# A change to a kernel

A Trainium2 kernel in raw Bass. Each change is traced through the code before it is run; then its result is given, and at the end why.

## The inputs

From the reference program:

~~~python
D_MODEL = 1024
BATCH = 1
SEQ = 1024
DEPTH = 2
DEC_BATCH = 1
DEC_SEQ = 32
PAST_LEN = 2048
CHUNK = 64
HEAD_DIM = 64
A_HEADS = 6
A_KV_HEADS = 2
A_GROUP = A_HEADS // A_KV_HEADS
WINDOW = 128
A_PAST_CHUNKS = WINDOW // CHUNK
B_HEADS = 5
B_PAST_CHUNKS = 8
B_REACH = B_PAST_CHUNKS * CHUNK
B_MAX_REL = 256
B_REL_SIZE = B_MAX_REL + CHUNK
C_HEADS = 5
C_QBLOCK = 128
FORGET_BIAS = 3.0
T5_BUCKETS = 32
T5_MAX_DIST = 128
D_FF = 4 * D_MODEL
ALPHA = (2 * DEPTH) ** 0.25
BETA = (8 * DEPTH) ** -0.25
LN_EPS = 1e-5
RMS_EPS = 1e-6
A_Q_W = A_HEADS * HEAD_DIM
A_KV_W = A_KV_HEADS * HEAD_DIM
B_W = B_HEADS * HEAD_DIM
C_W = C_HEADS * HEAD_DIM
IN_SIZES = (A_Q_W, A_KV_W, A_KV_W, B_W, B_W, B_W, C_W, C_W, C_W, C_HEADS)
IN_W = sum(IN_SIZES)
IN_SPLITS = tuple(sum(IN_SIZES[: i + 1]) for i in range(len(IN_SIZES) - 1))
kernel_name = "hybrid_streaming_encoder_step"
_drawn_inputs = setup_inputs
def setup_inputs(seed: int = 0) -> dict:
    key = jax.random.key(seed)
    ks = jax.random.split(key, 32)
    f32 = jnp.float32
    def nrm(k, shape, s=1.0):
        return s * jax.random.normal(k, shape, f32)
    la = min(WINDOW, PAST_LEN)
    lb = min(B_REACH, PAST_LEN)
    return {
        "x_prompt": nrm(ks[0], (BATCH, SEQ, D_MODEL)),
        "x_sample": nrm(ks[1], (DEC_BATCH, DEC_SEQ, D_MODEL)),
        "cache_a_k": nrm(ks[2], (DEPTH, DEC_BATCH, la, A_KV_HEADS, HEAD_DIM)),
        "cache_a_v": nrm(ks[3], (DEPTH, DEC_BATCH, la, A_KV_HEADS, HEAD_DIM)),
        "cache_b_k": nrm(ks[4], (DEPTH, DEC_BATCH, lb, B_HEADS, HEAD_DIM)),
        "cache_b_v": nrm(ks[5], (DEPTH, DEC_BATCH, lb, B_HEADS, HEAD_DIM)),
        "cache_c_k": nrm(ks[6], (DEPTH, DEC_BATCH, PAST_LEN, C_HEADS, HEAD_DIM)),
        "cache_c_v": nrm(ks[7], (DEPTH, DEC_BATCH, PAST_LEN, C_HEADS, HEAD_DIM)),
        "cache_c_lf": jax.nn.log_sigmoid(nrm(ks[8], (DEPTH, DEC_BATCH, PAST_LEN, C_HEADS)) + FORGET_BIAS),
        "c_prompt": nrm(ks[9], (BATCH, D_MODEL)),
        "c_sample": nrm(ks[10], (DEC_BATCH, D_MODEL)),
        "w_ada": nrm(ks[11], (DEPTH, D_MODEL, 6 * D_MODEL), D_MODEL ** -0.5),
        "b_ada": nrm(ks[12], (DEPTH, 6 * D_MODEL), 0.02),
        "w_in": nrm(ks[13], (DEPTH, D_MODEL, IN_W), D_MODEL ** -0.5),
        "a_sink": nrm(ks[14], (DEPTH, A_HEADS), 0.5),
        "t5_table": nrm(ks[15], (T5_BUCKETS, A_HEADS), 0.5),
        "b_rel": nrm(ks[16], (DEPTH, B_HEADS, B_REL_SIZE), 0.5),
        "b_f": FORGET_BIAS + nrm(ks[17], (DEPTH, C_HEADS), 0.5),
        "g_out": 1.0 + nrm(ks[18], (DEPTH, D_MODEL), 0.05),
        "w_out": nrm(ks[19], (DEPTH, D_MODEL, D_MODEL), BETA * D_MODEL ** -0.5),
        "ln1_g": 1.0 + nrm(ks[20], (DEPTH, D_MODEL), 0.05),
        "ln1_b": nrm(ks[21], (DEPTH, D_MODEL), 0.02),
        "w1": nrm(ks[22], (DEPTH, D_MODEL, D_FF), D_MODEL ** -0.5),
        "w2": nrm(ks[23], (DEPTH, D_FF, D_MODEL), BETA * D_FF ** -0.5),
        "ln2_g": 1.0 + nrm(ks[24], (DEPTH, D_MODEL), 0.05),
        "ln2_b": nrm(ks[25], (DEPTH, D_MODEL), 0.02),
    }
def setup_inputs(seed=0):
    import zlib
    import numpy as np
    out = dict(_drawn_inputs(seed))
    spreads = {}
    factors = {'cache_c_lf': 4.447, 'a_sink': 8.0, 'g_out': 3.925}
    for name, (base, spread) in spreads.items():
        noise = np.random.default_rng([zlib.crc32(name.encode()), seed]).standard_normal(out[name].shape)
        drawn = base * np.exp(spread * noise) if base else spread * noise
        out[name] = jnp.asarray(drawn.astype(out[name].dtype))
    for name, factor in factors.items():
        out[name] = (out[name] * factor).astype(out[name].dtype)
    return out
~~~

## The kernel

This version passes the check below. Parts that the changes do not touch are left out, as marked.

~~~python
import math
from contextlib import ExitStack
import numpy as np
import concourse.bass as bass
from concourse import mybir
F32 = mybir.dt.float32
F32R = mybir.dt.float32r
ALU = mybir.AluOpType
ACT = mybir.ActivationFunctionType
AX_X = mybir.AxisListType.X
P = 128
D = 1024
KT = D // P
DEPTH = 2
SEQ, DEC = 1024, 32
PAST = 2048
T = SEQ + DEC
NPT = SEQ // P
NTT = NPT + 1
NB = 352
# ... lines 21 to 23 left out
ALPHA = float((2 * DEPTH) ** 0.25)
LN_EPS, RMS_EPS = 1e-5, 1e-6
QSCALE = HD ** -0.5
MASKED = -1.0e30
IN_CH, OUT_CH = 10, 4
# ... lines 29 to 36 left out
CW = 2048
# ... lines 38 to 41 left out
VW = KT * VC
FROWS, CROWS = NTT * 5, PAST // P * 5
EXT_A, EXT_B = 2 * P + 127, 5 * P + 127
def rows_of(t):
    return P if t < NPT else DEC
def build(nc, io):
# ... lines 48 to 65 left out
    def at(name, off, shape, dt=F32):
        assert sbase + off + size(shape) <= limit, (name, sbase + off + size(shape), limit)
        return nc.alloc_sbuf_tensor_at(name, shape, dt, offset=sbase + off)
    with ExitStack() as ctx:
        def sem(name):
            return ctx.enter_context(nc.semaphore(name))
# ... lines 72 to 76 left out
        ident = keep("ident", [P, P])
        causal = keep("causal", [P, P])
        one = keep("one", [CROWS, 1])
        eps = keep("ln_eps", [P, 1])
# ... lines 81 to 84 left out
        mods = keep("mods", [P, 48, 2])
# ... lines 86 to 93 left out
        mvb = keep("tile_mean_var", [P, NTT, 2])
        rsb = keep("tile_rsqrt", [P, 5, 3 * NTT])
        mx = keep("row_max", [P, 4, 6])
        fig = at("row_figures", pos[0], [P, 7, NTT])
# ... lines 98 to 101 left out
        W0 = pos[0]
        WB = 4 * VW
        raw = [at(f"w_raw{s}", W0 + s * WB, [P, VW]) for s in range(2)]
        w_hi = [at(f"w_hi{s}", W0 + (2 + s) * WB, [P, VW], F32R) for s in range(2)]
        w_lo = [at(f"w_lo{s}", W0 + (4 + s) * WB, [P, VW], F32R) for s in range(2)]
        U0 = W0 + 6 * WB
        Q0 = U0 + 67584
# ... lines 109 to 114 left out
        ada_b = [at(f"w_ada_b{s}", Q0 + 16640 + s * 4096, [P, D]) for s in range(2)]
        ada_prod = [at(f"ada_products{s}", Q0 + 24832 + s * 4096, [P, D]) for s in range(2)]
        ada_v = [at("w_ada_v", Q0, [P, D])]
        ada_junk_v = at("ada_products_v", Q0 + 4096, [P, D])
        row_junk_i = at("row_products_i", Q0 + 86016, [P, D])
        row_junk = at("row_products", W0 + WB, [P, D])
        gate_s = at("gate_sample", W0 + WB + 4096, [DEC, D])
        gate_p = at("gate_prompt", Q0 + 86016, [P, D])
        wo_hi = w_hi + [at(f"w_out_hi{s}", Q0 + 8192 + 16384 * s, [P, CW], F32R) for s in range(2)]
        wo_lo = w_lo + [at(f"w_out_lo{s}", Q0 + 16384 + 16384 * s, [P, CW], F32R) for s in range(2)]
# ... lines 125 to 130 stand in the diff
        KS0 = V0 + (size([P, NTT, VF]) + 31) // 32 * 32
        k_st = at("k_stage", KS0, [P, KVW])
        r_x, r_y, r_o = (at(f"cache_forget_{n}", KS0 + 512 * i, [CROWS, P])
                         for i, n in enumerate("xyo"))
# ... lines 135 to 138 left out
        turned = [at(f"turned_tile{s}", Q0 + 4096 * s, [P, SEQ]) for s in range(2)]
        acc = at("acc_t", Q0 + 7168, [P, KT, T])
        ln_g = at("ln_gain", Q0 + 77824, [P, D])
        ln_b = at("ln_bias", Q0 + 81920, [P, D])
# ... lines 143 to 182 left out
        psum = ctx.enter_context(nc.psum_tensor("psum", [P, 8, 512], F32))
        lin = [psum[:, 0:3, 0:NB], psum[:, 3:6, 0:NB]]
        wide = [psum[:, 2 * i:2 * i + 2, :].rearrange("p a b -> p (a b)") for i in range(4)]
        tr2 = [w.rearrange("p (b c) -> p b c", c=P) for w in wide]
        all_sems = []
        def S(name):
            s = sem(name)
            all_sems.append(s)
            return s
# ... lines 192 to 194 left out
        class Own:
            def __init__(self, eng, own):
                self.eng, self.own, self.count, self.last = eng, own, counts, None
            def did(self, ins, s=None):
                s = self.own if s is None else s
                ins.then_inc(s, 1)
                self.count[id(s)] = self.count.get(id(s), 0) + 1
                self.last = (s, self.count[id(s)])
            def settle(self):
                self.eng.wait_ge(*self.last)
# ... lines 205 to 208 left out
        row_x = [sem(f"x_rows_loaded{t}") for t in range(NTT)]
# ... lines 210 to 226 left out
        def sp_conditions(sp, stage, l, first=0, last=None):
# ... lines 228 to 249 left out
        raw_in = [S("weights_loaded0"), S("weights_loaded1")]
        raw_free, w_ready, w_used, pool_step = S("raw_free"), S("weights_split"), S("split_free"), S("pool_steps")
# ... lines 252 to 296 left out
        def pool_weights(pool, first, count):
            if first < IN_CH:
                for n in range(first, first + count):
                    pool_split(pool, n, n % 2)
            else:
                pairs(pool, first, count, lambda n, s: pool_split(pool, n, s))
# ... lines 303 to 311 left out
        def tile_stats(own, x, t, done=None):
            r, s = rows_of(t), t % 2
            for h in range(2):
                own.did(own.eng.bn_stats(stats[0:r, s, h, :], x[:, 512 * h:512 * h + 512]))
            own.settle()
            own.did(own.eng.bn_aggr(mvb[0:r, t, :], stats[0:r, s, :, :].rearrange("p a b -> p (a b)")), done)
# ... lines 318 to 325 left out
        def refine_tiles(own, w, count, root_ready, done):
            own.eng.wait_ge(root_ready, count)
            v, r0, x, out = (rsb[:, i, 0:w] for i in (0, 2, 3, 4))
# ... lines 329 to 342 left out
        def turned_feed(pe, use, depth, turn_tiles=None):
# ... lines 344 to 346 left out
            mm.then_inc(t_turned, 1)
            for k in range(KT + 1):
                if k < KT:
                    pe.wait_ge(t_read, base + k + 1)
# ... lines 351 to 355 left out
                    mm.then_inc(t_turned, 1)
                if k >= 1:
                    pe.wait_ge(t_lo, base + k + 1)
                    depth(k - 1)
        def turned_project(pe, use, n, s, done):
            def depth(k):
                if k == 0:
                    pe.wait_ge(w_ready, n + 1)
                for m in range(2):
                    c = 256 * k + P * m
                    for b in range(3):
                        for w, a in ((w_hi, u_hi), (w_lo, u_hi), (w_hi, u_lo)):
                            mm = pe.matmul(lin[m][:, b, :], w[s][:, c:c + P], a[:, k, b * NB:(b + 1) * NB],
                                           start=(k == 0 and w is w_hi and a is u_hi), stop=(k == KT - 1 and a is u_lo))
                    if k == KT - 1:
                        mm.then_inc(done, 1)
            turned_feed(pe, use, depth)
        def read_turned_rows(act, use, scale, shift, between=None):
            base = (KT + 1) * use
            for k in range(KT):
                act.wait_ge(t_turned, base + k + 2)
                if k >= 1:
                    act.wait_ge(t_lo, base + k)
                if shift is None:
                    act.activation(turned[k % 2][:], wide[3], ACT.Copy, scale=scale[:, k:k + 1]).then_inc(t_read, 1)
                else:
                    act.activation(turned[k % 2][:], wide[3], ACT.Identity, bias=mods[:, shift + k, 0:1],
                                   scale=mods[:, scale + k, 0:1]).then_inc(t_read, 1)
                if between is not None:
                    between(k)
        def split_turned_rows(own, use, scale, shift):
            dve, base = own.eng, (KT + 1) * use
            rows = turned[1][:, 0:KT * DEC].rearrange("p (k c) -> p k c", c=DEC)
            src = psum[:, 6, 0:KT * DEC].rearrange("p (k c) -> p k c", c=DEC)
            wide_of = lambda a: a.rearrange("p (k c) -> p k c", c=1).broadcast_to([P, KT, DEC])
            hi, lo = u_hi[:, :, SEQ:T], u_lo[:, :, SEQ:T]
            dve.wait_ge(t_turned, base + 1)
            gain = scale[:, :] if shift is None else mods[:, scale:scale + KT, 1]
            own.did(dve.tensor_tensor(rows, src, wide_of(gain), ALU.mult))
            own.settle()
            dve.sem_inc(t_read, 1)
            if shift is not None:
                own.did(dve.tensor_tensor(rows, rows, wide_of(mods[:, shift:shift + KT, 1]), ALU.add))
                own.settle()
            own.did(dve.tensor_copy(hi, rows))
            own.settle()
            own.did(dve.tensor_tensor(lo, rows, hi.bitcast(F32), ALU.subtract))
            own.settle()
            dve.sem_inc(t_lo, 1)
            for k in range(KT):
                hi, lo = u_hi[:, k, 0:SEQ], u_lo[:, k, 0:SEQ]
                dve.wait_ge(t_read, base + k + 2)
                own.did(dve.tensor_copy(hi, turned[k % 2][:]))
                own.settle()
                dve.tensor_tensor(lo, turned[k % 2][:], hi.bitcast(F32), ALU.subtract).then_inc(t_lo, 1)
        def turn(pe, dst, src, r, done):
            for k in range(KT):
                mm = pe.transpose(dst[:, k, 0:r], src[0:r, k * P:(k + 1) * P], ident[0:r, 0:r])
            mm.then_inc(done, 1)
        t_turned, t_read, t_lo = S("rows_turned"), S("turned_rows_read"), S("turned_rows_low")
        r_var, r_log, r_root, dve_step = S("rows_var"), S("rows_log"), S("rows_root"), S("dve_steps")
# ... lines 417 to 443 left out
        f_mm, f_ev = S("f_out_done"), S("f_out_read")
        f_rms_act = S("f_normed_act")
        f_figures, f_rms_bc, f_sq = S("f_figures"), S("f_normed_bc"), S("f_squares")
        f_rms = S("f_normed")
        f_ln, f_gp, f_gate = S("f_ln_loaded"), S("f_gate_rows"), S("f_gate_read")
# ... lines 449 to 454 stand in the diff
        h_sqd, h_hid, h_rdy = S("h_squared"), S("h_high"), S("h_ready")
        heads = []
        for h in range(AH):
# ... lines 458 to 462 left out
        def row_count(t, l, n):
            return 16 * (3 * l + 2 + n if t < NPT else 2 * l + 1 + n)
        GROUPS = ((0, 384), (384, 320), (704, 320))
        NORM_DVE, NORM_ACT, NORM_POOL = (0, 3, 5, 8), (1, 4, 6), (2, 7)
        def norm_rows(eng, tiles, done):
            for t in tiles:
                r = rows_of(t)
                x = x_all[0:r, t, :]
                eng.tensor_scalar(x, x, rsb[0:r, 4, t:t + 1], rsb[0:r, 3, t:t + 1], ALU.mult, ALU.add).then_inc(done, 1)
        def norm_rows_act(act, tiles, done):
            for t in tiles:
                r = rows_of(t)
                x = x_all[0:r, t, :]
                act.activation(x, x, ACT.Identity, bias=rsb[0:r, 3, t:t + 1], scale=rsb[0:r, 4, t:t + 1]).then_inc(done, 1)
        def sp_chunks(sp, l, first=0, last=None):
# ... lines 478 to 498 left out
        def begin_sp(sp, l):
            sp_weights(sp, l, 0, 2)
            sp.dma_start(g_out[:], io["g_out_t"][l]).then_inc(par_in, 16)
            sp.dma_start(sink[:], io["a_sink"][bass.ds(l, 1), :].broadcast_to([P, AH])).then_inc(par_in, 16)
            sp.dma_start(b_f[:], io["b_f"][bass.ds(l, 1), :].broadcast_to([P, CH])).then_inc(par_in, 16)
# ... lines 504 to 513 left out
        def begin_dve(dve, l):
            own = Own(dve, dve_step)
            figures_begin(own)
            for t in range(NTT):
                dve.wait_ge(row_x[t], 16)
# ... lines 519 to 538 left out
        def chain_stores(sp, u, dst, first, last):
            for t in range(first, last):
                if t < NPT:
                    sp.wait_ge(f_x1, NPT * u + t + 1)
                else:
                    sp.wait_ge(f_last, u + 1)
                sp.dma_start(dst(t), x_all[0:rows_of(t), t, :]).then_inc(f_st[t % 4], 16)
        def stored(t, u):
            return 16 * ((3 if t % 4 == 0 else 2) * u + t // 4 + 1)
        def chain_stored(sp, uses):
            for i in range(4):
                sp.wait_ge(f_st[i], 16 * uses * (3 if i == 0 else 2))
        def chain_pool(own, u, first, last):
            pool = own.eng
            for t in range(first, last):
                x = x_all[:, t, :]
                pool.wait_ge(f_yn, NPT * u + t + 1)
                own.did(pool.tensor_tensor(x, x, ln_g[:], ALU.mult))
                own.settle()
                own.did(pool.tensor_tensor(x, x, ln_b[:], ALU.add), f_x1)
        def chain_act(act, u, junk_rows, final):
            own = Own(act, act_step)
            def roots(n):
                t = min(n, NPT)
                r = rows_of(t)
                act.wait_ge(f_var, (NTT + (not final)) * u + n + 1)
                own.did(act.activation(fig[0:r, 1, t:t + 1], fig[0:r, 0, t:t + 1], ACT.Ln))
                own.settle()
                own.did(act.activation(fig[0:r, 2, t:t + 1], fig[0:r, 1, t:t + 1], ACT.Exp, scale=-0.5), f_root)
# ... lines 568 to 571 left out
            def norm(t, done):
                x = x_all[:, t, :]
                own.did(act.activation(x, x, ACT.Identity, bias=fig[:, 3, t:t + 1], scale=fig[:, 4, t:t + 1]), done)
            def second_sums(t):
                x = x_all[:, t, :]
                act.wait_ge(f_x1, NPT * u + t + 1)
                own.settle()
                own.did(act.activation(junk_rows[:], x, ACT.Copy, accum_out=fig[:, 5, t:t + 1]))
                own.settle()
                own.did(act.activation(fig[:, 6, t:t + 1], fig[:, 5, t:t + 1], ACT.Copy, scale=-1.0 / D))
                own.settle()
                own.did(act.activation(junk_rows[:], x, ACT.Square, bias=fig[:, 6, t:t + 1], accum_out=fig[:, 0, t:t + 1]))
                own.settle()
# ... lines 585 to 599 left out
        def chain_dve(own, u, rows, loaded, gate, after_sums, final):
            dve = own.eng
            def sum_rows(t):
                r = rows_of(t)
                out, x = wide[t % 3][0:r, :], x_all[0:r, t, :]
                if gate is not None and t == NPT:
                    dve.wait_ge(f_gate, 2)
                dve.wait_ge(f_mm, NTT * u + t + 1)
                dve.wait_ge(row_x[t], row_count(t, *loaded))
                if gate is not None:
                    own.did(dve.tensor_tensor(out, out, gate(t), ALU.mult))
                    own.settle()
                own.did(dve.scalar_tensor_tensor(x, rows[0:r, t, :], ALPHA, out, ALU.mult, ALU.add), f_ev)
                own.settle()
                first_figures(t)
            def first_figures(t):
                r = rows_of(t)
                tile_stats(own, x_all[0:r, t, :], t)
                own.settle()
                own.did(dve.tensor_scalar(fig[0:r, 0, t:t + 1], mvb[0:r, t, 1:2], LN_EPS, None, ALU.add), f_var)
            def refine(t, minus_mean, done):
                r = rows_of(t)
                v, r0, shift, scale = (fig[0:r, i, t:t + 1] for i in (0, 2, 3, 4))
                own.did(dve.scalar_tensor_tensor(scale, r0, v, r0, ALU.mult, ALU.mult))
                own.settle()
                own.did(dve.tensor_scalar(scale, scale, -0.5, 1.5, ALU.mult, ALU.add))
                own.settle()
                own.did(dve.tensor_tensor(scale, scale, r0, ALU.mult))
                own.settle()
                if minus_mean is None:
                    ins = dve.scalar_tensor_tensor(shift, mvb[0:r, t, 0:1], -1.0, scale, ALU.mult, ALU.mult)
                else:
                    ins = dve.tensor_tensor(shift, minus_mean, scale, ALU.mult)
                own.did(ins, done)
            def second(t):
                dve.wait_ge(f_sum, NPT * u + t + 1)
                own.did(dve.tensor_scalar(fig[:, 0, t:t + 1], fig[:, 0, t:t + 1], 1.0 / D, LN_EPS, ALU.mult, ALU.add))
                own.settle()
                refine(t, fig[:, 6, t:t + 1], f_fig2)
            def normed(t, done=None):
                r = rows_of(t)
                x = x_all[0:r, t, :]
                own.settle()
                own.did(dve.tensor_scalar(x, x, fig[0:r, 4, t:t + 1], fig[0:r, 3, t:t + 1], ALU.mult, ALU.add), done)
            roots = (NTT + (not final)) * u
# ... lines 645 to 764 left out
        for l in range(DEPTH):
# ... lines 766 to 814 left out
            with nc.Block() as block:
# ... lines 816 to 876 left out
                def _(pool):
# ... lines 878 to 897 left out
                    done = 2
# ... lines 899 to 957 left out
                def _(act):
# ... lines 959 to 961 left out
                    def sums(first, last):
                        for q in range(first, last):
                            i, c = q // 2, q % 2
                            act.wait_ge(b_prod, q + 1)
                            act.activation(ada_prod[c][:], ada_prod[c][:], ACT.Copy,
                                           accum_out=mods[:, 16 + i, c:c + 1]).then_inc(b_sum, 1)
# ... lines 968 to 1121 left out
            with nc.Block() as block:
# ... lines 1123 to 1166 left out
                def _(pool):
                    own = Own(pool, d_pool)
                    def normed(hn):
                        o, s = o_h[hn % 2], hn % 2
                        pool.wait_ge(d_den, hn + 1)
                        pool.wait_ge(d_out, NPT * (hn + 1))
                        inv = rden[:, NPT * s:NPT * (s + 1)].rearrange("p (a b) -> p a b", b=1).broadcast_to([P, NPT, HD])
                        own.settle()
                        own.did(pool.tensor_tensor(o[:], o[:], inv, ALU.mult), d_norm)
                        own.settle()
# ... lines 1177 to 1274 left out
                def _(act):
# ... lines 1276 to 1283 left out
                    def probs(n):
# ... lines 1285 to 1292 left out
                        act.activation(lg[n % 3][:, 0:nb * P], lg[n % 3][:, 0:nb * P], ACT.Exp, bias=nmx[:, c], scale=-1.0,
                                       accum_out=den[:, c]).then_inc(d_ex, 1)
# ... lines 1295 to 1313 left out
                def _(dve):
# ... lines 1315 to 1325 left out
                    def logits(n):
# ... lines 1327 to 1334 left out
                        if g == "c":
                            bias = bias_h[s][:, 0:w]
                        else:
                            bias = bias_h[s][:, span[g] * P - w:span[g] * P]
# ... lines 1339 to 1409 left out
            def squares(act, t):
# ... lines 1411 to 1415 left out
                act.activation(junk_a[0:r, 0:w], attended(t, 0, w), ACT.Square,
                               accum_out=rsb[0:r, 0, 3 * t:3 * t + 1]).then_inc(f_sq, 1)
# ... lines 1418 to 1426 left out
            with nc.Block() as block:
                @block.sync
                def _(sp):
                    def bias(n):
# ... lines 1431 to 1539 left out
                def _(act):
                    load_tables(act)
                    def keys_out(g):
                        dst, src = read_keys(g)
                        act.wait_ge(e_ktr, g + 1)
                        act.activation(dst, src, ACT.Copy).then_inc(e_kev[0], 1)
                    def probs(n):
# ... lines 1547 to 1554 left out
                        act.activation(lg_s[n % 2][0:r, 0:w], lg_s[n % 2][0:r, 0:w], ACT.Exp, bias=nmx[0:r, c], scale=-1.0,
                                       accum_out=den[0:r, c]).then_inc(e_ex, 1)
                        if g == "a":
                            act.activation(esk[0:r, c], sink_two[0:r, n - FIRST_A:n - FIRST_A + 1], ACT.Exp, bias=nmx[0:r, c]).then_inc(e_es, 1)
                    def read_turned(n):
# ... lines 1560 to 1564 left out
                        act.activation(pt_s[n % 2][:, 0:nb, 0:r],
                                       wide[2][:, 0:nb * 64].rearrange("p (b c) -> p b c", c=64)[:, :, 0:r],
                                       ACT.Copy).then_inc(e_ev, 1)
                        act.activation(pt_n[n % 2][:, 0:r], new, ACT.Copy).then_inc(e_ev, 1)
# ... lines 1569 to 1579 left out
                def _(dve):
# ... lines 1581 to 1585 left out
                    def logits(n):
# ... lines 1587 to 1591 left out
                        bias = bias_s[n % 2]
# ... lines 1593 to 1599 left out
                        for i, (c0, w) in enumerate(cs):
# ... lines 1601 to 1603 left out
                            low = mx[0:r, n % 4, i:i + 1] if len(cs) > 1 else nmx[0:r, n % 4:n % 4 + 1]
# ... lines 1605 to 1636 left out
                    dve.sem_inc(e_two, 1)
# ... lines 1638 to 1640 left out
                    for k in range(NI + 2):
                        if k < NI:
                            logits(k)
                        if k >= 2:
                            head_out(k - 2)
                        if k >= 3:
# ... lines 1647 to 1652 stand in the diff
            def figure_columns(g, n):
                return rsb[:, 4, 0:3 * NPT].rearrange("p (t g) -> p t g", g=3)[:, :, g:g + 1].broadcast_to([P, NPT, n])
            with nc.Block() as block:
                @block.sync
                def _(sp):
                    sp_weights(sp, l, IN_CH + 2, OUT_CH - 2)
                    sp.wait_ge(t_turned, 2 * (KT + 1))
                    if l > 0:
                        chain_stored(sp, 1)
                    for t in range(NTT):
                        r = rows_of(t)
                        sp.dma_start(x_all[0:r, t, :], x_rows(l, t)).then_inc(row_x[t], 16)
                        if t == 2:
                            sp.dma_start(ln_g[:], io["ln1_g"][bass.ds(l, 1), :].broadcast_to([P, D])).then_inc(f_ln, 16)
                            sp.dma_start(ln_b[:], io["ln1_b"][bass.ds(l, 1), :].broadcast_to([P, D])).then_inc(f_ln, 16)
                    sp_weights(sp, l, UP0, 1)
                    chain_stores(sp, USE, lambda t: scr_x1[t * P:t * P + rows_of(t), :], 0, NTT)
                @block.gpsimd
                def _(pool):
                    own = Own(pool, pool_row)
                    pool.wait_ge(f_figures, 1)
                    pool.tensor_tensor(scaled_ident[2][:], ident_rows, figure_columns(2, P), ALU.mult).then_inc(f_rms, 1)
                    for g, c0 in ((1, 640), (2, 704)):
                        x = x_all[:, 0:NPT, c0:c0 + HD]
                        pool.tensor_tensor(x, x, figure_columns(g, HD), ALU.mult).then_inc(f_rms, 1)
# ... lines 1678 to 1687 stand in the diff
                        for k in range(KT):
                            mm = pe.matmul(out[0:r, k * P:(k + 1) * P], mods[:, 16 + k, c:c + 1].broadcast_to([P, r]), ident[:],
                                           start=True, stop=True)
                        mm.then_inc(f_gp, 1)
                    def depth(t, k, half):
                        r = rows_of(t)
                        c = D * (k % 2) + 512 * half
                        for w, u in ((wo_hi, u_hi), (wo_lo, u_hi), (wo_hi, u_lo)):
                            mm = pe.matmul(bank_pair(t)[0:r, 512 * half:512 * half + 512], u[:, k, t * P:t * P + r],
                                           w[k // 2][:, c:c + 512], start=(k == 0 and w is wo_hi and u is u_hi),
# ... lines 1698 to 1713 left out
                    def first_three(k):
                        if k == 0:
                            pe.wait_ge(f_gate, 1)
                        if k % 2 == 0:
                            pe.wait_ge(w_ready, IN_CH + k // 2 + 1)
                        for t in range(3):
                            for half in range(2):
                                mm = depth(t, k, half)
                            if k == KT - 1:
# ... lines 1723 to 1734 stand in the diff
                    act.wait_ge(f_gp, 1)
                    act.activation(gate_p[:], wide[0], ACT.Copy).then_inc(f_gate, 1)
                    squares(act, NPT)
                    tile_roots(act, 3 * NTT, 2 - USE, r_var, r_log, r_root)
                    act.wait_ge(f_figures, 1)
                    for g, (c0, w) in enumerate(GROUPS):
                        x = x_all[0:DEC, NPT, c0:c0 + w]
                        act.activation(x, o_smp[:, c0:c0 + w], ACT.Copy, scale=rsb[0:DEC, 4, 3 * NPT + g:3 * NPT + g + 1]).then_inc(f_rms_act, 1)
                    read_turned_rows(act, 1, g_out, None)
# ... lines 1744 to 1750 stand in the diff
                    own.did(dve.memset(fig[:, 6, :], 0.0))
                    squares_bc(own, NPT)
                    own.settle()
                    dve.wait_ge(f_sq, 1 + NTT)
                    squares = rsb[:, 0, :].rearrange("p (t g) -> p t g", g=3)
                    own.did(dve.tensor_scalar(squares[:, :, 0:1], squares[:, :, 0:1], 1.0 / GROUPS[0][1], RMS_EPS,
                                              ALU.mult, ALU.add))
                    own.settle()
                    own.did(dve.tensor_scalar(squares[:, :, 1:3], squares[:, :, 1:3], 1.0 / GROUPS[1][1], RMS_EPS,
                                              ALU.mult, ALU.add), r_var)
                    refine_tiles(own, 3 * NTT, 2 - USE, r_root, f_figures)
                    own.settle()
                    for g in range(2):
# ... lines 1764 to 1771 stand in the diff
                def step(i, par):
                    up(i, (UP0 + 1) % 2, 2 * i + (UP0 - 1), 10 * i - 8, par, False)
                    down(i - 1, UP0 % 2, 2 * i + UP0, 10 * i - 6, 1 - par, False)
                step(1, 1)
                with eng.Fori(0, (MLP_BLK - 2) // 2) as j:
                    for r in range(2):
                        step(2 * j + (r + 2), r)
                down(MLP_BLK - 1, LASTN % 2, LASTN, 10 * MLP_BLK - 8, (MLP_BLK - 1) % 2, True)
            with nc.Block() as block:
                @block.sync
                def _(sp):
                    sp_weights(sp, l, UP0 + 1, 1)
                    sp_weights(sp, l, UP0 + 2, 2 * MLP_BLK - 2)
                    chain_stored(sp, USE + 1)
                    sp.wait_ge(h_mm, 10 * MLP_BLK - 8)
                    mlp_rows_loaded(sp, 0, NTT)
                    if l + 1 < DEPTH:
                        sp_chunks(sp, l + 1, 0, 3)
                @block.gpsimd
                def _(pool):
                    def low(i, m, par):
                        pool.wait_ge(h_hid, 2 * i + (m + 1))
                        pool.tensor_tensor(h_lo[par][:, m, :], h_r[m][:], h_hi[par][:, m, :].bitcast(F32),
                                           ALU.subtract).then_inc(h_rdy, 1)
                    def up(i, s, n, g, par, first):
                        if not first:
                            pool_split(pool, n + 1, 1 - s)
                        low(i, 0, par)
                        if first:
                            low(i, 1, par)
                    def down(i, s, n, g, par, last):
# ... lines 1803 to 1816 stand in the diff
                            pe.wait_ge(h_ev[m], 5 * i - 3)
                            three_pass(pe, lin[m], s, [256 * k + P * m for k in range(KT)], u_hi, u_lo).then_inc(h_mm, 1)
                    def down(i, s, n, g, par, last):
                        pe.wait_ge(w_ready, n + 1)
                        pe.wait_ge(h_rdy, 2 * i + 2)
                        for m in range(KT):
                            pe.wait_ge(h_ev[m % 2], 5 * i + (2 + m // 2 + (not last)))
                            three_pass(pe, lin[m % 2], s, [D * k + P * m for k in range(2)], h_hi[par], h_lo[par])\
                                .then_inc(h_mm, 1)
                    mlp(pe, up, down)
                @block.scalar
                def _(act):
# ... lines 1829 to 1835 stand in the diff
                                act.wait_ge(h_rdy, 2 * i + (m - 1))
# ... lines 1837 to 1842 stand in the diff
                    mlp(act, up, lambda *a: None)
                @block.vector
                def _(dve):
                    def square(i, m, first):
# ... lines 1847 to 1851 left out
                    def down(i, s, n, g, par, last):
                        for m in range(KT):
                            dve.wait_ge(h_mm, g + (m + 1))
                            if m == KT - 1:
                                dve.sem_inc(w_used, 1)
                            for b0, b1, c0, c1, c in ((0, 2, 0, NB, 0), (2, 3, 0, SEQ - 2 * NB, 0), (2, 3, SEQ - 2 * NB, NB, 1)):
                                a = acc[:, m, b0 * NB + c0:(b1 - 1) * NB + c1].rearrange("p (b c) -> p b c", b=b1 - b0)
                                y = lin[m % 2][:, b0:b1, c0:c1]
                                if isinstance(i, int) and i == 0:
                                    ins = dve.tensor_scalar(a, y, mods[:, 40 + m, c:c + 1], None, ALU.mult)
# ... lines 1862 to 1869 stand in the diff
            numbers = sorted(s.num for s in all_sems)
            assert numbers == list(range(numbers[0], numbers[-1] + 1))
            nc.gpsimd.sem_clear(range(numbers[0], numbers[-1] + 1))
            nc.all_engine_barrier()
        with nc.Block() as block:
# ... lines 1875 to 1880 left out
            def _(pool):
                own = Own(pool, pool_row)
                pool.wait_ge(f_ln, 32)
# ... lines 1884 to 1919 left out
def kernel(x_prompt, x_sample, cache_a_k, cache_a_v, cache_b_k, cache_b_v, cache_c_k, cache_c_v, cache_c_lf,
# ... lines 1921 to 1959 left out
    io, ins = {}, {}
    for name, a in arrays.items():
        a = np.ascontiguousarray(a)
        ins[f"in_{name}"] = a
        io[name] = nc.dram_tensor(f"in_{name}", a.shape, mybir.dt.from_np(a.dtype), kind="ExternalInput").ap()
    for name, shape in _OUT_SHAPES.items():
        io[name] = nc.dram_tensor(f"out_{name}", shape, F32, kind="ExternalOutput").ap()
# ... lines 1967 to 1973 left out
~~~

## The check

Each version is built for the chip and then run in the instruction-level simulator with its race detector on. The run must end, and the outputs must be finite and agree with the reference within bounds. A version can fail by a data race, a semaphore race, a deadlock, NaN or inf, wrong values, a read of memory that it has not written, or a refusal by the build. The simulator fills memory that was never written with NaN and refuses most reads of bytes that still belong to an earlier tile. The race detector takes semaphore waits and drains, with what follows from them, as order. Queue order serves between TensorE's matmuls and transposes, except in the row-tile case below; on another engine it does not order a compute instruction's write after an earlier compute instruction's read, whatever the distance. It also counts as data races, when nothing orders them, two engines on one PSUM bank and 32-partition quadrant, reads included; two matmuls from different row tiles of one tiling mode into one bank and quadrant; and two Pool instructions in which different Q7 cores both read or both write the same 16 partitions, the cores being counted from each operand's start partition. A wait on an engine's compute instruction covers its earlier compute instructions. Most reads of SBUF or PSUM bytes last written under another tensor's name are refused, padding included.

## Change 1, to the kernel above

~~~diff
--- before.py
+++ after.py
@@ -125,6 +125,9 @@
         x_all = at("row_tiles", Q0 + 40960, [P, NTT, D])
         u_hi = at("u_hi", U0, [P, KT, T], F32R)
         u_lo = at("u_lo", U0 + 33792, [P, KT, T], F32R)
+        u_raw = at("u_rows_turned", U0 + 33792, [P, KT, T])
+        up_hi = at("w_up_hi", Q0, [P, CW], F32R)
+        up_lo = at("w_up_lo", W0, [P, CW], F32R)
         qk = at("qk_t", Q0, [P, Q_TILES + K_TILES, T])
         V0 = Q0 + (Q_TILES + K_TILES) * T * 4
         v_tok = at("v_rows", V0, [P, NTT, VF])
@@ -449,6 +452,7 @@
         f_var, f_root, f_fig, f_yn, f_x1, f_sum, f_xn = (S("f_variances"), S("f_roots"), S("f_row_figures"), S("f_sum_normed"),
                                                          S("f_x1"), S("f_second_sums"), S("f_x1_normed"))
         f_fig2, f_last = S("f_second_figures"), S("f_sample_x1")
+        u_half, u_high, f_xs = S("u_half_read_vector"), S("u_tiles_high"), S("f_sample_normed")
         f_st = [S(f"rows_stored{i}") for i in range(4)]
         act_step, pool_row = S("act_steps"), S("pool_rows")
         h_mm, h_ev = S("h_tile_done"), [S("h_tile_read0"), S("h_tile_read1")]
@@ -1647,6 +1651,159 @@
                             squares_bc(own, k - 3)
             UP0 = IN_CH + OUT_CH
             USE = min(l, 1)
+            FED = 2 * (KT + 1)
+            def first_up(pe, b):
+                for m in range(2):
+                    for k in range(KT):
+                        c = 256 * k + P * m
+                        for w, a in ((up_hi, u_hi), (up_lo, u_hi), (up_hi, u_lo)):
+                            mm = pe.matmul(lin[m][:, b, :], w[:, c:c + P], a[:, k, b * NB:(b + 1) * NB],
+                                           start=(k == 0 and w is up_hi and a is u_hi), stop=(k == KT - 1 and a is u_lo))
+                    if b == 2:
+                        mm.then_inc(h_mm, 1)
+            def out_act(act, u, junk_rows):
+                own = Own(act, act_step)
+                def roots(n):
+                    t = min(n, NPT)
+                    r = rows_of(t)
+                    act.wait_ge(f_var, (NTT + 1) * u + n + 1)
+                    own.did(act.activation(fig[0:r, 1, t:t + 1], fig[0:r, 0, t:t + 1], ACT.Ln))
+                    own.settle()
+                    own.did(act.activation(fig[0:r, 2, t:t + 1], fig[0:r, 1, t:t + 1], ACT.Exp, scale=-0.5), f_root)
+                def norm(t, done):
+                    x = x_all[:, t, :]
+                    own.did(act.activation(x, x, ACT.Identity, bias=fig[:, 3, t:t + 1], scale=fig[:, 4, t:t + 1]), done)
+                def second_sums(t):
+                    x = x_all[:, t, :]
+                    act.wait_ge(f_x1, NPT * u + t + 1)
+                    own.settle()
+                    own.did(act.activation(junk_rows[:], x, ACT.Copy, accum_out=fig[:, 5, t:t + 1]))
+                    own.settle()
+                    own.did(act.activation(fig[:, 6, t:t + 1], fig[:, 5, t:t + 1], ACT.Copy, scale=-1.0 / D))
+                    own.settle()
+                    own.did(act.activation(junk_rows[:], x, ACT.Square, bias=fig[:, 6, t:t + 1], accum_out=fig[:, 0, t:t + 1]))
+                    own.settle()
+                    own.did(act.activation(fig[:, 1, t:t + 1], fig[:, 0, t:t + 1], ACT.Ln, scale=1.0 / D, bias=eps[:]))
+                    own.settle()
+                    own.did(act.activation(fig[:, 2, t:t + 1], fig[:, 1, t:t + 1], ACT.Exp, scale=-0.5), f_sum)
+                def first_norm(t):
+                    act.wait_ge(f_fig, NTT * u + t + 1)
+                    norm(t, f_yn)
+                def second_norm_of(t):
+                    act.wait_ge(f_fig2, NPT * u + t + 1)
+                    act.wait_ge(f_st[t % 4], stored(t, u))
+                    norm(t, f_xn)
+                def read_half(t):
+                    act.wait_ge(t_turned, FED + t + 1)
+                    for k in range(KT // 2):
+                        ins = act.activation(u_raw[:, k, t * P:(t + 1) * P], psum[:, 6, k * P:(k + 1) * P], ACT.Identity,
+                                             bias=mods[:, 24 + k, 0:1], scale=mods[:, 32 + k, 0:1])
+                    ins.then_inc(t_read, 1)
+                for j in range(NTT):
+                    if j >= 1:
+                        second_sums(j - 1)
+                    roots(j)
+                    if j < NPT:
+                        first_norm(j)
+                    if j >= 1:
+                        second_norm_of(j - 1)
+                    if j >= 2:
+                        read_half(j - 2)
+                roots(NTT)
+                read_half(NPT - 1)
+            def out_dve(own, u):
+                dve = own.eng
+                def first_figures(t):
+                    r = rows_of(t)
+                    tile_stats(own, x_all[0:r, t, :], t)
+                    own.settle()
+                    own.did(dve.tensor_scalar(fig[0:r, 0, t:t + 1], mvb[0:r, t, 1:2], LN_EPS, None, ALU.add), f_var)
+                def sum_rows(t):
+                    r = rows_of(t)
+                    out, x = wide[t % 3][0:r, :], x_all[0:r, t, :]
+                    if t == NPT:
+                        dve.wait_ge(f_gate, 2)
+                    dve.wait_ge(f_mm, NTT * u + t + 1)
+                    dve.wait_ge(row_x[t], row_count(t, l, 1))
+                    own.did(dve.tensor_tensor(out, out, gate_p[:] if t < NPT else gate_s[:], ALU.mult))
+                    own.settle()
+                    own.did(dve.scalar_tensor_tensor(x, x, ALPHA, out, ALU.mult, ALU.add), f_ev)
+                    own.settle()
+                    first_figures(t)
+                def refine(t, minus_mean, done):
+                    r = rows_of(t)
+                    v, r0, shift, scale = (fig[0:r, i, t:t + 1] for i in (0, 2, 3, 4))
+                    own.did(dve.scalar_tensor_tensor(scale, r0, v, r0, ALU.mult, ALU.mult))
+                    own.settle()
+                    own.did(dve.tensor_scalar(scale, scale, -0.5, 1.5, ALU.mult, ALU.add))
+                    own.settle()
+                    own.did(dve.tensor_tensor(scale, scale, r0, ALU.mult))
+                    own.settle()
+                    if minus_mean is None:
+                        ins = dve.scalar_tensor_tensor(shift, mvb[0:r, t, 0:1], -1.0, scale, ALU.mult, ALU.mult)
+                    else:
+                        ins = dve.tensor_tensor(shift, minus_mean, scale, ALU.mult)
+                    own.did(ins, done)
+                def second(t):
+                    dve.wait_ge(f_sum, NPT * u + t + 1)
+                    own.did(dve.tensor_scalar(fig[:, 0, t:t + 1], fig[:, 0, t:t + 1], 1.0 / D, LN_EPS, ALU.mult, ALU.add))
+                    own.settle()
+                    refine(t, fig[:, 6, t:t + 1], f_fig2)
+                def normed(x, t, done):
+                    r = rows_of(t)
+                    own.settle()
+                    own.did(dve.tensor_scalar(x, x, fig[0:r, 4, t:t + 1], fig[0:r, 3, t:t + 1], ALU.mult, ALU.add), done)
+                def gains(first, count, c, r):
+                    return mods[:, first:first + count, c:c + 1].broadcast_to([P, count, r])
+                def read_half(t):
+                    h, c = KT // 2, slice(t * P, (t + 1) * P)
+                    dve.wait_ge(t_turned, FED + t + 1)
+                    own.did(dve.tensor_tensor(u_raw[:, h:KT, c], psum[:, 7, :].rearrange("p (k c) -> p k c", c=P),
+                                              gains(32 + h, h, 0, P), ALU.mult), u_half)
+                    own.settle()
+                    own.did(dve.tensor_tensor(u_raw[:, h:KT, c], u_raw[:, h:KT, c], gains(24 + h, h, 0, P), ALU.add))
+                    own.settle()
+                    dve.wait_ge(t_read, FED + t + 1)
+                    own.did(dve.tensor_copy(u_hi[:, :, c], u_raw[:, :, c]), u_high)
+                for j in range(NTT):
+                    sum_rows(j)
+                    if j == NTT - 1:
+                        dve.sem_inc(w_used, OUT_CH)
+                    dve.wait_ge(f_root, (NTT + 1) * u + j + 1)
+                    refine(j, None, f_fig)
+                    if j == NTT - 1:
+                        break
+                    if j >= 1:
+                        second(j - 1)
+                    if j >= 2:
+                        read_half(j - 2)
+                t, x = NPT, x_all[0:DEC, NPT, :]
+                second(NPT - 1)
+                normed(x, t, None)
+                dve.wait_ge(f_ln, 32 * (u + 1))
+                own.settle()
+                own.did(dve.tensor_tensor(x, x, ln_g[0:DEC, :], ALU.mult))
+                own.settle()
+                own.did(dve.tensor_tensor(x, x, ln_b[0:DEC, :], ALU.add), f_last)
+                own.settle()
+                read_half(NPT - 2)
+                own.settle()
+                first_figures(t)
+                dve.wait_ge(f_root, (NTT + 1) * u + NTT + 1)
+                refine(t, None, None)
+                dve.wait_ge(f_st[0], stored(NPT, u))
+                normed(x, t, f_xs)
+                read_half(NPT - 1)
+                c = slice(SEQ, T)
+                dve.wait_ge(t_turned, FED + NTT)
+                own.did(dve.tensor_tensor(u_raw[:, :, c], psum[:, 6, 0:KT * DEC].rearrange("p (k c) -> p k c", c=DEC),
+                                          gains(32, KT, 1, DEC), ALU.mult))
+                own.settle()
+                own.did(dve.tensor_tensor(u_raw[:, :, c], u_raw[:, :, c], gains(24, KT, 1, DEC), ALU.add))
+                own.settle()
+                own.did(dve.tensor_copy(u_hi[:, :, c], u_raw[:, :, c]))
+                own.settle()
+                own.did(dve.tensor_tensor(u_lo[:, :, c], u_raw[:, :, c], u_hi[:, :, c].bitcast(F32), ALU.subtract))
             def bank_pair(t):
                 return wide[t % 3]
             ident_rows = ident[:].rearrange("p (t c) -> p t c", t=1).broadcast_to([P, NPT, P])
@@ -1678,10 +1835,24 @@
                     pool.wait_ge(t_lo, (KT + 1) + 2)
                     for j in (2, 3):
                         pool_split(pool, IN_CH + j, (IN_CH + j) % 2, wo_hi[j], wo_lo[j])
+                    pool.wait_ge(t_lo, 2 * (KT + 1))
+                    pool.wait_ge(raw_in[0], UP0 * 8 + 16)
+                    pool.tensor_copy(up_hi[:], raw[0][:, 0:CW]).then_inc(pool_step, 1)
+                    pool.wait_ge(pool_step, 2 * UP0 + 1)
+                    pool.tensor_tensor(up_lo[:], raw[0][:, 0:CW], up_hi[:].bitcast(F32), ALU.subtract).then_inc(pool_step, 1)
+                    pool.wait_ge(pool_step, 2 * UP0 + 2)
+                    pool.sem_inc(w_ready, 1)
+                    def low(t):
+                        x = (slice(None), slice(None), slice(t * P, (t + 1) * P))
+                        pool.wait_ge(u_high, t + 1)
+                        pool.tensor_tensor(u_lo[x], u_raw[x], u_hi[x].bitcast(F32), ALU.subtract).then_inc(t_lo, 1)
                     pool.wait_ge(f_ln, 32 * (USE + 1))
-                    chain_pool(own, USE, 0, NPT)
-                    pool.wait_ge(f_last, USE + 1)
-                    pool_weights(pool, UP0, 1)
+                    for t in range(NPT):
+                        chain_pool(own, USE, t, t + 1)
+                        if t >= 2:
+                            low(t - 2)
+                    low(NPT - 2)
+                    low(NPT - 1)
                 @block.tensor
                 def _(pe):
                     def gate_rows(c, r, out):
@@ -1723,12 +1894,35 @@
                                 mm.then_inc(f_mm, 1)
                     turned_feed(pe, 1, first_three, turn_scaled)
                     gate_rows(1, DEC, wide[3])
+                    def turn_tile(t):
+                        if t >= 1:
+                            pe.wait_ge(t_read, FED + t)
+                            pe.wait_ge(u_half, t)
+                        if t < NPT:
+                            pe.wait_ge(f_xn, NTT * USE + t + 1)
+                        else:
+                            pe.wait_ge(f_xs, 1)
+                        r = rows_of(t)
+                        for k in range(KT):
+                            mm = pe.transpose(wide[3][:, k * r:(k + 1) * r], x_all[0:r, t, k * P:(k + 1) * P], ident[0:r, 0:r])
+                        mm.then_inc(t_turned, 1)
+                    turn_tile(0)
                     for t in range(3, NTT):
                         pe.wait_ge(f_ev, NTT * USE + t - 2)
                         for half in range(2):
                             for k in range(KT):
                                 mm = depth(t, k, half)
                         mm.then_inc(f_mm, 1)
+                        turn_tile(t - 2)
+                    pe.wait_ge(w_ready, UP0 + 1)
+                    pe.wait_ge(f_ev, NTT * USE + NTT - 1)
+                    pe.wait_ge(t_lo, FED + 3)
+                    first_up(pe, 0)
+                    turn_tile(NPT - 1)
+                    pe.wait_ge(f_ev, NTT * USE + NTT)
+                    pe.wait_ge(t_lo, FED + 6)
+                    first_up(pe, 1)
+                    turn_tile(NPT)
                 @block.scalar
                 def _(act):
                     load_tables(act)
@@ -1744,7 +1938,7 @@
                     act.wait_ge(f_gp, 2)
                     act.wait_ge(raw_free, UP0 + 2)
                     act.activation(gate_s[:], wide[3][0:DEC, :], ACT.Copy).then_inc(f_gate, 1)
-                    chain_act(act, USE, row_junk, False)
+                    out_act(act, USE, row_junk)
                 @block.vector
                 def _(dve):
                     own = Own(dve, dve_step)
@@ -1764,8 +1958,7 @@
                         own.did(dve.tensor_tensor(scaled_ident[g][:], ident_rows, figure_columns(g, P), ALU.mult), f_rms_bc)
                     own.settle()
                     split_turned_rows(own, 1, g_out, None)
-                    chain_dve(own, USE, x_all, (l, 1), lambda t: gate_p[:] if t < NPT else gate_s[:],
-                              lambda: dve.sem_inc(w_used, OUT_CH), False)
+                    out_dve(own, USE)
             LASTN = UP0 + 2 * MLP_BLK - 1
             def mlp(eng, up, down):
                 up(0, UP0 % 2, UP0, 0, 0, True)
@@ -1803,14 +1996,13 @@
                         if not last:
                             pool_split(pool, n + 1, 1 - s)
                             low(i + 1, 1, 1 - par)
-                    pool.wait_ge(t_lo, 2 * (KT + 1) + 6)
                     pool_weights(pool, UP0 + 1, 1)
                     mlp(pool, up, down)
                 @block.tensor
                 def _(pe):
                     def up(i, s, n, g, par, first):
                         if first:
-                            turned_project(pe, 2, n, s, h_mm)
+                            first_up(pe, 2)
                             return
                         pe.wait_ge(w_ready, n + 1)
                         for m in range(2):
@@ -1829,7 +2021,6 @@
                     load_tables(act)
                     act.sem_inc(h_ev[0], 1)
                     act.sem_inc(h_ev[1], 1)
-                    read_turned_rows(act, 2, 32, 24)
                     def up(i, s, n, g, par, first):
                         for m in range(2):
                             if not first:
@@ -1837,6 +2028,8 @@
                             act.wait_ge(h_mm, g + (m + 1))
                             if m == 1:
                                 act.sem_inc(w_used, 1)
+                                if first:
+                                    act.sem_inc(raw_free, 1)
                             act.activation(h_r[m][:].rearrange("p (b c) -> p b c", c=NB), lin[m], ACT.Relu).then_inc(h_ev[m], 1)
                             act.wait_ge(h_sqd, 2 * i + (m + 1))
                             act.activation(h_hi[par][:, m, :], h_r[m][:], ACT.Copy).then_inc(h_hid, 1)
@@ -1862,8 +2055,6 @@
                                 else:
                                     ins = dve.scalar_tensor_tensor(a, y, mods[:, 40 + m, c:c + 1], a, ALU.mult, ALU.add)
                             ins.then_inc(h_ev[m % 2], 1)
-                    split_turned_rows(Own(dve, dve_step), 2, 32, 24)
-                    dve.wait_ge(t_lo, 3 * (KT + 1))
                     mlp(dve, up, down)
             nc.all_engine_barrier()
             counts.clear()
~~~

### Trace

1. The hunks in order.
- Buffers: `u_raw` shares its address with `u_lo`. `up_hi` lies at `Q0` (8192 bytes) and `up_lo` at `W0`, where `raw[0]` starts.
- Semaphores `u_half`, `u_high`, `f_xs` are added.
- `first_up`, `out_act`, `out_dve` are added. They use banks 0 to 7, `fig`, `x_all`, `t_read`, `t_turned`, `f_*`.
- Pool in the out block splits chunk UP0 by hand and does `low(t)` per tile. `pool_weights(pool, UP0, 1)` goes.
- PE in the out block gets `turn_tile` on `wide[3]`, plus `first_up(0)` and `first_up(1)`.
- ACT and DVE call the new chains.
- MLP block: Pool drops its `t_lo` wait, PE does `first_up(2)`, ACT gains `act.sem_inc(raw_free, 1)`, and the turned passes go.

2. Are `Q0..Q0+8192` free for `up_hi`? `turned[0]` and `turned[1]` fill exactly that range and `wo_hi[2]` starts at Q0+8192. Pool first does `pool.wait_ge(t_lo, 2 * (KT + 1))`, which is 18. `split_turned_rows` gives 9 per use, the eighteenth on the last subtraction, which reads `turned[1]`. DVE has by then waited for every ACT write of `turned`. `acc` overlaps up_hi's last 1024 bytes, but DVE writes it only after a down matmul's `h_mm`, later on PE than `first_up(2)`. Closed.

3. `up_lo` is written over `raw[0]` in place: same element, same address. Between the copy and the subtraction stands `wait_ge(pool_step, 2 * UP0 + 1)` = 29, with two steps per earlier split (28). `raw_in[0]` at 14*8+16 = 128 is eight loads (chunks 0, 2, .., 14). Then `w_ready` reaches 15 after step 30. Closed inside the out block; the bytes stay live as `up_lo` until `first_up(2)` ends.

4. `u_raw` over `u_lo`: does the out projection still read those bytes? `depth(t, ...)` reads only columns of tile t. Tile t of `u_raw` is written after `turn_tile(t)`, which waits `f_xn`, which descends from `f_mm` of tile t. DVE copies all eight k after `t_read` FED+t+1 and its own settle; Pool's `low` waits `u_high`. Each byte is thus written as `u_raw` before being read under that name, and as `u_lo` before PE reads it. For b=0, columns 0..351 lie in tiles 0..2, and PE waits FED+3. For b=1, columns up to 703 lie in tiles up to 5, and PE waits FED+6. The sample columns finish before the block ends, ahead of b=2. Closed.

5. PSUM banks. `first_up(0)` writes banks 0 and 3. The last users are t=6 (banks 0, 1) and t=7 (2, 3). `f_ev` of NTT*USE+8 covers sums 0 to 7. `first_up(1)` writes banks 1 and 4, with t=8 in banks 4, 5; the wait is +9. Each group owns its bank, so a `start` clears no other group; the Trainium skill's PSUM page says that the clear covers the whole bank in the written quadrants. `wide[3]` is banks 6 (ACT) and 7 (DVE). PE overwrites only after `t_read` FED+t and `u_half` t. For the sample tile DVE reads bank 6 after ACT's last read has met `t_read` FED+8. Closed.

6. Can the chains deadlock?
- First trips: PE completes tiles 0..2, then `turn_tile(0)` needs `f_xn` +1. ACT gives it at j=1, from DVE `second(0)` at j=1.
- Middle: PE t=5, then `turn_tile(3)` needs `f_xn` +4, ACT at j=4. That needs tile 4's sum, already issued by PE. Pool's `low(t-2)` follows `chain_pool(t)`, so DVE's next `second` is not held by it.
- Last: DVE does `second(7)`, sample gain, `read_half(6)`, then sample figures. ACT does `read_half(6)` at j=8 before `roots(NTT)`. `turn_tile(7)` waits `f_xn` +8 and `turn_tile(8)` waits `f_xs`. No cycle appears.
- The base NTT*USE for `f_xn` in layer 1 rests on lines left out.

7. Operand legality. DVE takes one PSUM input per instruction, Pool has only SBUF operands, and transposes are at most 128 by 128. Same-engine chains settle. `normed` writes the sample row after `f_st[0]` reaches `stored(NPT, u)`. No fault here.

8. `raw_free` needs its count redone. In the out block ACT does `act.wait_ge(raw_free, UP0 + 2)` = 16 before writing `gate_s` into `raw[1]`. The value must be 16 once splits 0..13 are done, since in the old code chunk UP0's split came after this wait had been passed. The count therefore runs two ahead, and the load of chunk n, which needs splits up to n-2, fits a wait for n+1. The body of `sp_weights` is left out.

9. The old order: split of 14 made 17, which let chunk 16 into `raw[0]`; split of 15 made 18, which let chunk 17 into `raw[1]`. In the new version Pool's hand-written split of 14 increments `pool_step` and `w_ready` but never `raw_free`. So 16 stands at the start of the MLP block. Two increments then come from two engines: `act.sem_inc(raw_free, 1)` after `first_up(2)`, and the split of 15 in `pool_weights(pool, UP0 + 1, 1)`.

10. Is Pool's increment ordered after ACT's? The old `pool.wait_ge(t_lo, 2 * (KT + 1) + 6)` is removed. Split 15 needs load 15, which SP issues first, with `raw_free` 16 already met. Would it also wait for `w_used` 17, ACT's other increment? `w_used` is 12 until DVE adds OUT_CH at the end of the projection. Chunk 11 is split into `w_hi[1]` before that, so a rule of at least n+2 is impossible; n+1 fits, which for 15 is 16, already reached. The body of `pool_split` is left out, but the printed counts leave no other order.

11. The consequence: SP's load of chunk 16 waits for 17, and either increment can meet it. If Pool's comes first, the DMA overwrites `raw[0]`, which is `up_lo`, while PE still reads `up_lo` in the 48 matmuls of `first_up(2)`. If ACT's comes first, the bytes are safe in that run, yet the wait is still satisfiable by an unordered increment. A semaphore race exists on every schedule, a data overwrite only on some.

12. Weighing: the out block traces clean in banks, aliases and waits. The fault forecast is `raw_free` at 17, incremented by ACT and Pool with nothing between them. It should appear as a semaphore race, with a data race on `up_lo` as the lesser alternative. What is uncertain is the unprinted body of `sp_weights` and `pool_split`.

Verdict before the run: it fails with a semaphore race (chance of passing: 24 in 100).

### Result

The version failed with a semaphore race.

~~~text
SemaphoreRace: Pool (I-10121) increments semaphore 137:raw_free from 17 to 18 and is not ordered after SP (I-24114)'s wait for it >= 17, which can be met by Activation (I-11438) (incremented it to 17) and also by this update: on hardware the wait may pass after either.
~~~

## Trying a fix

Steps 9 to 11 found it: SP (I-24114) waits for `raw_free` >= 17, Activation (I-11438) supplies 17 after `first_up(2)`, and Pool's increment from 17 to 18 (I-10121), likely split 15's, is unordered. One engine, Pool, should give both increments, the first after `h_mm` reaches 2.

~~~diff
--- before.py
+++ after.py
@@ -1997,4 +1997,6 @@
                             pool_split(pool, n + 1, 1 - s)
                             low(i + 1, 1, 1 - par)
+                    pool.wait_ge(h_mm, 2)
+                    pool.sem_inc(raw_free, 1)
                     pool_weights(pool, UP0 + 1, 1)
                     mlp(pool, up, down)
@@ -2029,6 +2031,4 @@
                             if m == 1:
                                 act.sem_inc(w_used, 1)
-                                if first:
-                                    act.sem_inc(raw_free, 1)
                             act.activation(h_r[m][:].rearrange("p (b c) -> p b c", c=NB), lin[m], ACT.Relu).then_inc(h_ev[m], 1)
                             act.wait_ge(h_sqd, 2 * i + (m + 1))
~~~

`h_mm` at 2 covers every read of `up_lo`, so Pool's 17 releases `raw[0]` safely, and split 15's 18 follows it on the same engine. Totals stay unchanged. `first_up(2)` waits for nothing from Pool in the MLP block, so the new wait closes no cycle. The left-out bodies of `sp_weights` and `pool_split`, and a second fault hidden by this race, are what could still fail it. Chance of passing: 82 in 100.

The patched version passed the check.

The check accepts Pool giving both counts, with the first held until `h_mm` reaches 2; the patched version was not run on a chip. This cures the fault, since no second engine pays and `up_lo` has been read before `raw[0]` is released. It gives up an overlap: `pool_weights(pool, UP0 + 1, 1)` may no longer run beside `first_up(2)`. That the increment to 18 is split 15's rests on the unprinted `pool_split`, and that the wait for 17 guards the load of chunk 16 into `raw[0]` rests on the unprinted `sp_weights`.

## Why change 1 failed

The rule that decides: an increment that a wait did not count, but by which the wait can also be met, must be ordered after that wait, or after the increments that the wait counted. Pool's increment to 18 was ordered after neither. Before the change, chunk UP0 went through `pool_weights(pool, UP0, 1)` like its successor, so both releases likely came from Pool in queue order, and `up_lo` did not exist.

A chip can be harmed: had Pool come first, the DMA could land in `raw[0]`, at `W0` like `up_lo`, while PE reads `up_lo`. The code shows the overlap; that order was not run.

The trace in hindsight. Steps 9 to 11 decided it and named the reported pair, ACT and Pool, at 17. Steps 8 and 10 rested on the unprinted `sp_weights` and `pool_split`. The message bears out step 8's count and step 10's finding that Pool's increment is unordered; step 10's `w_used` rule stays inferred. Step 11 is loose where it says PE reads `up_lo` "in the 48 matmuls of `first_up(2)`": there are 48 matmuls (2 by 8 by 3), but only the 16 with `up_lo` as weights read it. The patched version settles step 6's open base `NTT * USE` for `f_xn`, and the clean findings of steps 2 to 7, under the check. The lesser fault, the overwrite of `up_lo`, is closed there by `pool.wait_ge(h_mm, 2)` ahead of the release.

To carry over. When a change takes one buffer release out of a shared split routine and pays it from another engine, list who increments that semaphore around each wait value, and check that each increment the wait does not count is ordered after the wait or after the increments that it counts. Check separately that the buffer's new reader, here PE through `up_lo`, is done before the refill.
